# A change to a kernel

A Trainium2 kernel in raw Bass. Each change is traced through the code before it is run; then its result is given, and at the end why.

## The inputs

From the reference program:

~~~python
D_MODEL = 2048
BATCH = 1
SEQ = 256
DEPTH = 1
ATTN_WIDTH = D_MODEL // 2
ATTN_HEAD_DIM = 128
N_ATTN_HEADS = ATTN_WIDTH // ATTN_HEAD_DIM
SSM_WIDTH = D_MODEL - ATTN_WIDTH
SSM_HEAD_DIM = 64
N_SSM_HEADS = SSM_WIDTH // SSM_HEAD_DIM
N_SSM_GROUPS = 2
SSM_HEADS_PER_GROUP = N_SSM_HEADS // N_SSM_GROUPS
D_STATE = 128
SSM_CONV = 4
SSM_CHUNK = 256
SSM_CONV_CH = SSM_WIDTH + 2 * N_SSM_GROUPS * D_STATE
MOBA_BLOCK = 256
MOBA_TOPK = 3
MOBA_Q_CHUNK = 32
REL_BUCKETS = 32
REL_MAX_DIST = 128
FFN_DIM = 5632
FFN_CONV = 3
IN_COLS = 3 * ATTN_WIDTH + 2 * SSM_WIDTH + 2 * N_SSM_GROUPS * D_STATE + N_SSM_HEADS
EPS = 1e-6
D_MIX = D_MODEL
D_RWKV = D_MIX // 2
RWKV_HEAD = 64
RWKV_HEADS = D_RWKV // RWKV_HEAD
D_POOL = D_MIX - D_RWKV
POOL_WINDOWS = (2, 4, 8, 16)
N_POOL_GROUPS = len(POOL_WINDOWS)
POOL_GROUP = D_POOL // N_POOL_GROUPS
DECAY_LORA = max(32, int(round(1.8 * D_RWKV ** 0.5 / 32)) * 32)
AAA_LORA = max(32, int(round(1.8 * D_RWKV ** 0.5 / 32)) * 32)
def setup_inputs(seed=0):
    out = dict(first_inputs(seed))
    for name, value in second_inputs(seed + 1).items():
        if name != "x":
            out[name + "_2"] = value
    return out
def setup_inputs(seed=0):
    import zlib
    import numpy as np
    out = dict(_drawn_inputs(seed))
    spreads = {}
    factors = {'b_ada': 3.378,
     'norm_mix_g': 2.854,
     'attn_norm_g': 4.889,
     'conv_ssm_b': 8.0,
     'd_skip': 21.514,
     'ssm_norm_g': 4.38,
     'norm_ffn_g': 3.214,
     'conv_ffn_b': 8.0,
     'b_ada_2': 3.534,
     'w2_2': 2.808,
     'a0_2': 5.474,
     'ln_x_w_2': 5.15,
     'ln_x_b_2': 33.223,
     'pool_b_2': 21.428,
     'conv_b_2': 8.0,
     'pool_scale_2': 3.737,
     'norm2_g_2': 3.203}
    for name, (base, spread) in spreads.items():
        noise = np.random.default_rng([zlib.crc32(name.encode()), seed]).standard_normal(out[name].shape)
        drawn = base * np.exp(spread * noise) if base else spread * noise
        out[name] = jnp.asarray(drawn.astype(out[name].dtype))
    for name, factor in factors.items():
        out[name] = (out[name] * factor).astype(out[name].dtype)
    return out
~~~

## The kernel

This version passes the check below. Parts that the changes do not touch are left out, as marked.

~~~python
from contextlib import ExitStack
import numpy as np
import concourse.bass as bass
from concourse import mybir
F32 = mybir.dt.float32
F32R = mybir.dt.float32r
ALU = mybir.AluOpType
ACT = mybir.ActivationFunctionType
AX_X = mybir.AxisListType.X
P = 128
D = 2048
T = 256
KT = D // P
WIDTH = 1024
HT = WIDTH // P
# ... lines 16 to 54 left out
U_KEPT = {"mid": UNITS, "end": UNITS + 2}
# ... lines 56 to 72 left out
CONSTS = [("ident", 128), ("ones", 128), ("head64", 128), ("low0", 64), ("up0", 64), ("lev", 5 * 64),
# ... lines 74 to 79 left out
def shape_constants():
# ... lines 81 to 84 left out
    put("ident", np.eye(P))
# ... lines 86 to 111 left out
class Steps:
# ... lines 113 to 119 left out
    def link(self, ins):
        self.add(ins)
        self.settle()
def build_program(nc, a, out):
    with ExitStack() as ctx:
        def sem(name):
            return ctx.enter_context(nc.semaphore(name))
        def sb(stack, name, shape, dt=F32):
            return stack.enter_context(nc.sbuf_tensor(name, shape, dt))
        with ExitStack() as under:
            w_lo = sb(under, "w_lo", [P, 4, UNIT], F32R)
# ... lines 131 to 134 left out
        with ExitStack() as under:
            rk_a = sb(under, "rk_a", [P, 4, T])
            y_raw = sb(under, "y_raw", [P, 4, T])
            pool_raw = sb(under, "pool_raw", [P, HT, T])
        x = sb(ctx, "x", [P, KT, T])
        with ExitStack() as under:
            kept_lo = sb(under, "kept_lo", [P, 2, UNIT], F32R)
        with ExitStack() as under:
# ... lines 143 to 148 stand in the diff
        with ExitStack() as under:
            x_tok = sb(under, "x_tok", [P, 2, WIDTH])
        with ExitStack() as under:
            prob_t_a = sb(under, "prob_t", [P, 4, 384])
        h_lo = sb(ctx, "h_lo", [P, KT, T], F32R)
        par = sb(ctx, "par", [P, NPAR])
        mod = sb(ctx, "mod", [P, 2 * MODS])
        gain = sb(ctx, "gain", [P, KT])
        half_shift = sb(ctx, "half_shift", [P, 1])
        ident = sb(ctx, "ident", [P, P])
        ones = sb(ctx, "ones", [P, P])
        with ExitStack() as under:
            scan_m = sb(under, "scan_m", [P, T])
            lora_wa = sb(under, "lora_wa", [P, 2, P])
        rstd = sb(ctx, "rstd", [P, 2, T])
        with ExitStack() as under:
            prod = sb(under, "prod", [P, 2, T])
        tmp = sb(ctx, "tmp", [P, 4, T])
        ps = ctx.enter_context(nc.psum_tensor("ps", [P, 8, 512], F32))
        with ExitStack() as s:
            first_raw = sb(s, "first_raw", [P, 4, D])
        with ExitStack() as s:
            hid_hi = sb(s, "hid_hi", [P, 2 * FFN_A, T], F32R)
            hid_lo = sb(s, "hid_lo", [P, 2 * FFN_A, T], F32R)
            conv_y = sb(s, "conv_y", [P, 2, 4, T])
# ... lines 174 to 182 stand in the diff
            v_tok = sb(s, "v_tok", [P, 2, WIDTH])
            tri = sb(s, "tri", [P, T])
            bias_row = sb(s, "bias_row", [HEADS, 384])
            relb = sb(s, "relb", [HEADS, BUCKETS])
            with ExitStack() as t:
                bias = [sb(t, "bias", [P, 4, T]), bias_b]
                logit = [sb(t, "logit", [P, 4, 384]), logit_b]
                prob_t = [prob_t_a, prob_t_b]
                att_m = [sb(t, f"att_m{b}", [P, 8]) for b in range(2)]
                att_s = [sb(t, f"att_s{b}", [P, 8]) for b in range(2)]
                att_r = [sb(t, f"att_r{b}", [P, 8]) for b in range(2)]
            with ExitStack() as t:
                dtcs = sb(t, "dtcs", [SSM_HEADS, 2, T])
                dt_tok = sb(t, "dt_tok", [P, 4, SSM_HEADS])
                with ExitStack() as v:
# ... lines 198 to 200 left out
        with ExitStack() as s:
# ... lines 202 to 206 left out
            ka1 = sb(s, "ka1", [P, HT])
# ... lines 208 to 210 left out
            with ExitStack() as t:
                pool_w = sb(t, "pool_w", [P, 2, 4, T])
                pool_t2 = sb(t, "pool_t2", [P, HT, T])
                pool_t = sb(t, "pool_t", [P, HT, T])
                recip = sb(t, "recip", [P, 4, T])
                u_pool = sb(t, "u_pool", [P, HT, T])
            with ExitStack() as t:
# ... lines 218 to 232 left out
        cs_rows = nc.dram_tensor("cs_rows", [SSM_HEADS, T], F32, kind="Internal")
# ... lines 234 to 243 left out
        sq_ready, sq_used, var_ready, root_ready, rstd_ready = (
            sem("sq_ready"), sem("sq_used"), sem("var_ready"), sem("root_ready"), sem("rstd_ready"))
        n_t, n_hi, n_lo = sem("n_t"), sem("n_hi"), sem("n_lo")
# ... lines 247 to 252 left out
        bias_built, bias_out, bias_in = sem("bias_built"), sem("bias_out"), [sem(f"bias_in{b}") for b in range(2)]
        lora_wa_in, lora_g_in, x_out = sem("lora_wa_in"), sem("lora_g_in"), sem("x_out")
        x_back = [sem(f"x_back{i}") for i in range(3)]
        def pcol(name, j=0, n=1, rows=P):
            return par[0:rows, PCOL[name] + j:PCOL[name] + j + n]
        def at(t3, j):
            return t3[:, bass.ds(j, 1), :].rearrange("p a t -> p (a t)")
        def col(t2, j):
            return t2[:, bass.ds(j, 1)]
        def pc(name, j):
            return par[:, bass.ds(PCOL[name] + j, 1)]
        made = {}
        def S(name):
# ... lines 266 to 271 stand in the diff
        def first_pair(q):
            return (SHIFT_M, SCALE_M)[q % 2] + q // 2
        def squares(k, n):
            return conv_y[:].rearrange("p a b t -> p (a b t)")[:, 2 * T * (k % 4):2 * T * (k % 4) + n * T]
        def square_sum(n):
            return silu_g[:].rearrange("p a t -> p (a t)")[:, 0:n * T]
        def ada_after(pairs, i):
            return range(pairs - 4 + i, pairs - 3 + i) if 0 <= pairs - 4 + i < pairs else ()
# ... lines 280 to 295 left out
        def _(sp):
            def load_w(u, slot, first=False):
                if not first:
                    sp.wait_ge(units_used, u - 1)
                src = a["w_stream"][bass.ds(u, 1)].rearrange("a p n -> p (a n)")
                sp.dma_start(w_raw[:, slot], src).then_inc(w_loaded[slot], 16)
# ... lines 302 to 310 left out
            def load_first_ada(q):
                if q >= 4:
                    sp.wait_ge(ada_done, q - 3)
                src = a["ada_stream"][first_pair(q)]
                sp.dma_start(first_raw[:, q % 4], src).then_inc(first_loaded[q % 4], 16)
# ... lines 316 to 330 left out
            sp.dma_start(ident[:], a["consts"][:, CCOL["ident"]:CCOL["ident"] + P]).then_inc(con_in, 16)
# ... lines 332 to 338 left out
            sp.wait_ge(units_used, U_OUT1 + 2)
            for q in range(4):
                src = bass.AP(tensor=cs_rows, offset=4 * q * T, ap=[[0, P], [T, 4], [1, T]])
                sp.dma_start(cs_b[:, 4 * q:4 * q + 4], src).then_inc(S(f"cs_in{q}"), 16)
            units(U_OUT1 + 3, U_OUT1 + 4)
            sp.wait_ge(bias_built, 1)
            sp.dma_start(scratch.ap(), bias_row[:]).then_inc(bias_out, 16)
# ... lines 346 to 352 stand in the diff
                sp.dma_start(bias[b][:], src).then_inc(bias_in[b], 16)
            def load_kept(name, k):
                src = a["w_stream"][U_KEPT[name] + k]
                sp.dma_start(kept_raw[:, k], src).then_inc(S(f"{name}_kept_in{k}"), 16)
            units(U_OUT1 + 4, U_DN1B + 8)
            load_kept("mid", 0)
            units(U_DN1B + 8, U_DN1B + 12)
            load_kept("mid", 1)
            units(U_DN1B + 12, U_LORA + 4)
            sp.wait_ge(n_lo, N_H2 + 4)
            sp.dma_start(recip[:].rearrange("p a t -> p (a t)"), a["consts"][:, CCOL["recip"]:CCOL["recip"] + 1024]).then_inc(pool_in, 16)
            def load_lora_wa(i):
                src = a["lora_wa"][2 * i:2 * i + 2].rearrange("a p n -> p a n")
                sp.dma_start(lora_wa[:], src).then_inc(lora_wa_in, 16)
            def load_lora_g(i):
                src = a["lora_g"][2 * i:2 * i + 2].rearrange("a p k n -> p a k n")
                sp.dma_start(lora_g[:], src).then_inc(lora_g_in, 16)
            load_lora_g(0)
            sp.wait_ge(n_lo, N_POOL)
            load_lora_wa(0)
            u = U_LORA + 4
            for i in range(4):
                fifth = U_RKV + 6 * i + 10
                while u <= fifth:
# ... lines 377 to 389 left out
                    if u == U_OUT2 + 4:
                        sp.wait_ge(n_lo, N_RWKV)
                        sp.dma_start(x[:, 8:16], x_kept[:, 8:16]).then_inc(x_back[2], 16)
                        sp.wait_ge(n_lo, N_RWKV + 4)
# ... lines 394 to 409 left out
        def ssm_head(pe, mm, h):
            pe.wait_ge(S("lm"), h + 1)
            j, rows = h // 2, slice(64 * (h % 2), 64 * (h % 2) + 64)
            if h % 2 == 0 and j >= 2:
                pe.wait_ge(S("ssm_y"), j - 1)
# ... lines 415 to 440 left out
        def wkv_pe(pe, mm, pair, i):
# ... lines 442 to 444 left out
            if i == 3:
                pe.wait_ge(n_lo, N_RWKV)
# ... lines 447 to 464 left out
            for s, g, b in both:
                pe.wait_ge(S("rk"), g + 1)
                pe.wait_ge(S("v_tok"), g + 1)
# ... lines 468 to 597 left out
        def _(pe):
            mm = nc.tensor.matmul
            pe.nop().then_inc(units_used, 2)
            def stat(s, tiles=None, b=0):
                if s:
                    pe.wait_ge(var_ready, s)
# ... lines 604 to 611 left out
            def chunk(u0, e0, n0, kind, n_all=UNITS, i0=0, added=None):
                def body(c, par_):
                    pe.wait_ge(act_evac, c + (e0 + 1))
                    pe.wait_ge(dve_evac, c + (e0 + 1))
                    for i in range(i0, 4):
                        pe.wait_ge(lo_ready, 4 * c + (u0 + i + 1))
                        pe.wait_ge(n_lo, min(n0 + (16 if kind == "tile" else 4 * i + 4), n_all))
# ... lines 619 to 703 left out
            def pair(u, n, k0, first, n0=None, ks=(0, 8)):
# ... lines 705 to 708 left out
                for k in range(*ks):
                    if n0 is not None:
                        pe.wait_ge(n_lo, n0 + k + 1)
# ... lines 712 to 717 left out
            def lora_tile(i):
# ... lines 719 to 722 left out
                for k in range(KT):
                    if i == 0:
                        pe.wait_ge(n_lo, N_H2 + k + 1)
# ... lines 726 to 730 left out
            for k in range(KT):
                pe.wait_ge(n_lo, N_H1 + k + 1)
# ... lines 733 to 746 left out
            for j in range(4):
                last = nc.tensor.transpose(ps[:, 0, 16 * j:16 * j + 16], dtcs[:, j // 2, (j % 2) * P:(j % 2) * P + P],
                                           ident[0:16, 0:16])
# ... lines 750 to 753 left out
                last = mm(ps[:, 1 + g, 256:384], xbc[:, 8 + g, P:T], xbc[:, 10 + g, P:T], start=True, stop=True)
            last.then_inc(S("cb"), 1)
            for t in range(2):
                for j in range(8):
                    last = nc.tensor.transpose(ps[:, 3 + 2 * t + j // 4, (j % 4) * P:(j % 4) * P + P],
                                               xbc[:, j, t * P:t * P + P], ident[:])
            last.then_inc(S("x_turned"), 1)
# ... lines 761 to 787 stand in the diff
            chunk_runs(pe, 0, 4, OUT1, chunk(U_OUT1, OUT1, N_ATT, "cols", N_F1))
            stat(4)
            chunk_runs(pe, 0, FFN_A, UP1A, chunk(U_UP1A, UP1A, N_F1, "cols"))
            down(U_DN1A, 0, UP1B, 2 * FFN_A)
            chunk(U_UP1B, UP1B, N_F1, "cols", added=0)(0, UP1B % 2)
            pe.wait_ge(down_evac, 8)
            chunk_runs(pe, 1, FFN_B, UP1B, chunk(U_UP1B, UP1B, N_F1, "cols"))
            down(U_DN1B, FFN_A, C_LORA, 2 * FFN_B, "mid")
# ... lines 796 to 821 left out
            for i in range(HT // 2):
# ... lines 823 to 835 left out
        def wkv_act(act, A, hi_unit, evac, i):
# ... lines 837 to 844 left out
            for s, g, b in both:
                act.wait_ge(S("lora_mm"), g + 1)
                A(wk[s][:, 0], ps[:, b, 0:T], ACT.Sigmoid, bias=pcol("w0", g))
                A(wk[s][:, 2], ps[:, b + 1, 0:T], ACT.Sigmoid, bias=pcol("a0", g)).then_inc(S("gates"), 1)
            for s, g, b in both:
                act.wait_ge(S("kk"), g + 1)
                A(wtmp[s][:, 3], wk[s][:, 3], ACT.Square).then_inc(S("kk_sq"), 1)
# ... lines 852 to 854 left out
            for s, g, b in both:
                nc.scalar.copy(ar[s][:, 0], rkv_tile(i, 2, s)).then_inc(S("vc"), 1)
            hi_unit(units[2])
            for s, g, b in both:
                act.wait_ge(S("v_turned"), g + 1)
                nc.scalar.copy(tok[s][:, 2], ps[:, b + 2, T:512].rearrange("p (b t) -> p b t", b=2)).then_inc(S("v_tok"), 1)
# ... lines 861 to 863 left out
            for s, g, b in both:
                act.wait_ge(S("kk_floor"), g + 1)
                A(wtmp[s][:, 3], wtmp[s][:, 3], ACT.Ln, scale=float(2 ** LN_SHIFT)).then_inc(S("kk_ln"), 1)
            for s, g, b in both:
                act.wait_ge(S("kk_ln"), g + 1)
                A(wtmp[s][:, 3], wtmp[s][:, 3], ACT.Exp, scale=-0.5, bias=half_shift[:, 0:1]).then_inc(S("kk_rsqrt"), 1)
            for s, g, b in both:
# ... lines 871 to 873 left out
                A(wtmp[s][:, 0], wtmp[s][:, 0], ACT.Exp, scale=-EXPM05).then_inc(S("decay_exps"), 1)
# ... lines 875 to 878 left out
            for m in range(5):
                for s, g, b in both:
                    act.wait_ge(S("half"), of(i, 5, m, s))
                    nc.scalar.copy(wtmp[s][:, 2], ps[:, b + 2, 0:T]).then_inc(S("yt"), 1)
# ... lines 883 to 889 left out
                if m == 2:
                    for s, g, b in both:
                        act.wait_ge(S("mv_mm"), g + 1)
                        nc.scalar.copy(wtmp[s][:, 1], ps[:, b, 0:T]).then_inc(S("mv"), 1)
            for q in range(4):
                p = slice(64 * (q % 2), 64 * (q % 2) + 64)
                for s, g, b in both:
                    act.wait_ge(S("u_mm"), of(i, 4, q, s))
                    nc.scalar.copy(u_tok[s][p, q // 2, :], ps[p, b, P:T]).then_inc(S("u"), 1)
            if i == 2:
                act.wait_ge(n_t, N_RWKV + 4)
                act.wait_ge(units_used, U_OUT2 + 2)
                nc.scalar.copy(h_hi[:, HT:KT], pool_raw[:]).then_inc(n_hi, 8)
            for s, g, b in both:
                act.wait_ge(S("y_mm"), g + 1)
                nc.scalar.copy(wk[s][:, 0], ps[:, b + 2, 0:T]).then_inc(S("y_states"), 1)
            for s, g, b in both:
                act.wait_ge(S("y_centred"), g + 1)
                A(wtmp[s][:, 0], wk[s][:, 0], ACT.Square).then_inc(S("y_sq"), 1)
            if i == 2:
                nc.scalar.copy(h_hi[:, 0:4], y_raw[:]).then_inc(n_hi, 4)
            for s, g, b in both:
                act.wait_ge(S("y_var"), g + 1)
                A(wtmp[s][:, 1], wtmp[s][:, 1], ACT.Ln).then_inc(S("y_ln"), 1)
            for s, g, b in both:
                act.wait_ge(S("y_ln"), g + 1)
                A(wtmp[s][:, 1], wtmp[s][:, 1], ACT.Exp, scale=-0.5).then_inc(S("y_rsqrt"), 1)
            if i >= 2:
                for s, g, b in both:
                    act.wait_ge(n_t, N_RWKV + g + 1)
                    nc.scalar.copy(h_hi[:, g], wtmp[s][:, 2]).then_inc(n_hi, 1)
        @block.scalar
        def _(act):
            A = nc.scalar.activation
            act.nop().then_inc(act_evac, 2)
            def hi(c, i, u0):
# ... lines 926 to 930 left out
                nc.scalar.copy(w_hi[:, slot], w_raw[:, slot]).then_inc(hi_ready, 1)
            def hi_unit(u):
# ... lines 933 to 935 left out
                nc.scalar.copy(w_hi[:, u % 4], w_raw[:, u % 4]).then_inc(hi_ready, 1)
            def chunk_done(c, u0):
                act.wait_ge(units_used, 4 * c + (u0 + 4 + 2))
            def stat(s, tiles, dst_free):
                act.wait_ge(n_lo, dst_free)
                for k, src in enumerate(tiles):
# ... lines 942 to 944 left out
                    A(tmp[:, q % 4], src, ACT.Square).then_inc(sq_ready, 1)
            def root(s):
                act.wait_ge(var_ready, s + 1)
                A(rstd[:, s % 2], rstd[:, s % 2], ACT.Sqrt).then_inc(root_ready, 1)
            def norm(n0, dst, shifts):
                for k in range(len(shifts)):
                    act.wait_ge(n_t, n0 + k + 1)
                    A(h_hi[:, dst + k], tmp[:, (n0 + k) % 4], ACT.Identity, bias=shifts[k]).then_inc(n_hi, 1)
# ... lines 953 to 974 left out
            zero = [pcol("zero")] * KT
            act.wait_ge(c_in, 16)
            A(ada_c[:], ada_c[:], ACT.Silu).then_inc(c_ready, 1)
# ... lines 978 to 982 left out
            for k in range(KT):
                act.wait_ge(n_t, N_H1 + k + 1)
                A(h_hi[:, k], tmp[:, k % 4], ACT.Identity, bias=mod[:, SHIFT_M + k:SHIFT_M + k + 1]).then_inc(n_hi, 1)
# ... lines 986 to 988 left out
            for e in range(2):
                nc.scalar.copy(qk[:, 8 * e:8 * e + 4].rearrange("p (b a) t -> p b (a t)", b=2),
                               ps[:, 4 * e:4 * e + 2, :]).then_inc(act_evac, 1)
            def in1_evac(c, par_):
# ... lines 993 to 996 left out
                elif c < 4:
                    for i in range(4):
                        j = 4 * (c - 1) + i
                        last = A(xbc[:, j], bank(4 * par_ + i), ACT.Identity, bias=pcol("ssm_cb", j),
                                 scale=pcol("ssm_cw", 4 * j + 3))
                    last.then_inc(act_evac, 1)
                elif c < 6:
                    j = 4 * (c - 4)
                    A(z_ssm[:, j:j + 4], ps[:, 4 * par_:4 * par_ + 4, 0:T], ACT.Silu).then_inc(act_evac, 1)
                else:
                    o = 512 * (c - 6)
                    nc.scalar.copy(v_tok[:, 0, o:o + 512], ps[:, 4 * par_, :]).then_inc(act_evac, 1)
            def in1_silu(c, par_):
                if 1 <= c < 4:
                    act.wait_ge(dve_evac, c + (IN1 + 3))
                    A(xbc[:, 4 * (c - 1):4 * c], xbc[:, 4 * (c - 1):4 * c], ACT.Silu).then_inc(S("xbc_silu"), 1)
            for c in range(1, 8):
# ... lines 1014 to 1019 left out
                if c == 3:
                    act.wait_ge(S("dt_in"), 1)
                    A(sp_w[:, 1], sp_w[:, 1], ACT.Exp).then_inc(S("dt_exp"), 1)
                    act.wait_ge(par_in, 16)
                    A(sp_w[:, 4, 0:1], pcol("a_log", rows=16), ACT.Exp).then_inc(S("dt_exp"), 1)
# ... lines 1025 to 1027 left out
            def decay_diff(h):
# ... lines 1029 to 1032 left out
                for t in range(2):
                    last = A(lm[:, h % 4, 256 * t:256 + 128 * t], cs_b[:, h, 128 * t:T], ACT.Relu,
                             bias=dt_tok[:, 2 + t, h:h + 1], scale=-1.0)
                last.then_inc(S("decay_diff"), 1)
            act.wait_ge(S("dt_tok"), 1)
            decay_diff(0)
            for h in range(SSM_HEADS):
                if h + 1 < SSM_HEADS:
                    decay_diff(h + 1)
                act.wait_ge(S("decay_diff"), h + 1)
                A(lm[:, h % 4], lm[:, h % 4], ACT.Exp, scale=-1.0).then_inc(S("decay"), 1)
# ... lines 1044 to 1061 stand in the diff
            norm(N_ATT, 0, zero[:8])
            def skip_evac(u0):
                def f(c, par_):
                    act.nop().then_inc(act_evac, 1)
                return (f, none, none)
            def hidden(e0, u0, hc0, par_name):
                def taps(c, par_):
                    chunk_done(c, u0)
                    for i in range(4):
                        o = 16 * c + 4 * i + 16 * (hc0 % (FFN_A + FFN_B))
                        last = A(conv_y[:, par_, i], bank(4 * par_ + i), ACT.Identity, bias=pc(par_name, o + 3),
                                 scale=pc(par_name, o + 2))
                    last.then_inc(act_evac, 1)
                def silu(c, par_):
                    act.wait_ge(dve_evac, c + (e0 + 3))
                    A(silu_g[:], conv_y[:, par_, 0:2], ACT.Silu).then_inc(hid_silu, 1)
                def upper(c, par_):
                    act.wait_ge(hid_prod, c + (hc0 + 1))
                    nc.scalar.copy(hid_hi[:, bass.ds(2 * c, 2)], prod[:]).then_inc(hid_hi_s, 1)
                return (taps, silu, upper)
            def hi_kept(name, k):
                act.wait_ge(S(f"{name}_kept_in{k}"), 16)
                nc.scalar.copy(kept_hi[:, k], kept_raw[:, k]).then_inc(S(name + "_kept_hi"), 1)
# ... lines 1085 to 1102 left out
            norm(N_F1, 0, [mod[:, SHIFT_F + k:SHIFT_F + k + 1] for k in range(KT)])
# ... lines 1104 to 1118 left out
            A(ada_c[:], ada_c[:], ACT.Silu).then_inc(c_ready, 1)
# ... lines 1120 to 1127 left out
            def tile_squares(name, n, order):
                for k, j in enumerate(order):
# ... lines 1130 to 1135 left out
                    last = A(dst[:, 0:T], x[:, j], ACT.Square)
# ... lines 1137 to 1150 left out
            def pool_evac(j):
                g, c = 3 - j, C_POOL + j
                act.wait_ge(units_used, U_POOL + 2 * j + 4)
                nc.scalar.copy(u_pool[:, 2 * g:2 * g + 2].rearrange("p a t -> p (a t)"), ps[:, c % 2, :]).then_inc(act_evac, 1)
# ... lines 1155 to 1169 left out
            A(wa_in[0:64, :], wa_in[0:64, :], ACT.Tanh).then_inc(S("lora_act"), 1)
            A(g_in[:, 0], g_in[:, 0], ACT.Sigmoid).then_inc(S("lora_act"), 1)
            A(g_in[0:32, 1], g_in[0:32, 1], ACT.Sigmoid).then_inc(S("lora_act"), 1)
# ... lines 1173 to 1187 left out
            for j in range(8):
                hi_unit(U_OUT2 + 10 + j)
                act.wait_ge(dve_evac, OUT2 + 8 + j + 3)
                for k in (2 * j, 2 * j + 1):
                    q = sq_base[7] + k
                    act.wait_ge(sq_used, q - 3)
                    A(tmp[:, q % 4], xs[k], ACT.Square).then_inc(sq_ready, 1)
# ... lines 1195 to 1202 left out
        def wkv_dve(dve, steps, lo_unit, evac, add_half, i):
            V = nc.vector
            stt, ts, tt = V.scalar_tensor_tensor, V.tensor_scalar, V.tensor_tensor
# ... lines 1206 to 1217 left out
            for s, g, b in both:
                ts(KK[s], rkv_tile(i, 1, s), pcol("k_k", g), None, ALU.mult).then_inc(S("kk"), 1)
# ... lines 1220 to 1226 left out
            for s, g, b in both:
                tt(wtmp[s][:, 0], CS[s], LW[s], ALU.subtract).then_inc(S("cs"), 1)
# ... lines 1229 to 1231 left out
            for s, g, b in both:
                dve.wait_ge(S("kk_sum"), g + 1)
                ts(wtmp[s][:, 3], ps[:, b + 1, T:512], L2_FLOOR, None, ALU.max).then_inc(S("kk_floor"), 1)
# ... lines 1235 to 1269 left out
            for s, g, b in both:
                V.memset(state[s][:], 0.0).then_inc(S("state"), 1)
# ... lines 1272 to 1289 left out
            for s, g, b in both:
                tt(mats[s][:].rearrange("p w k j -> p w (k j)"), products(b)[:, :, 1:4].rearrange("p w k j -> p w (k j)"),
                   wk_const("mask3", 3 * CHUNK).unsqueeze(1).to_broadcast([P, 4, 3 * CHUNK]), ALU.mult).then_inc(S("masked"), 1)
# ... lines 1293 to 1334 left out
            if i == 2:
                dve.wait_ge(n_hi, N_POOL + 8)
                tt(h_lo[:, HT:KT], pool_raw[:], h_hi[:, HT:KT].bitcast(F32), ALU.subtract).then_inc(n_lo, 8)
            for s, g, b in both:
                dve.wait_ge(S("y_sq_sum"), g + 1)
                ts(wtmp[s][:, 1], ps[:, b + 1, T:512], 1.0 / 64, GN_EPS, ALU.mult, ALU.add).then_inc(S("y_var"), 1)
            if i == 2:
                dve.wait_ge(n_hi, N_RWKV + 4)
                tt(h_lo[:, 0:4], y_raw[:], h_hi[:, 0:4].bitcast(F32), ALU.subtract).then_inc(n_lo, 4)
# ... lines 1344 to 1354 left out
            for s, g, b in both:
                dve.wait_ge(n_t, N_RWKV + g + 1)
                if i >= 2:
                    dve.wait_ge(n_hi, N_RWKV + g + 1)
                    tt(h_lo[:, g], wtmp[s][:, 2], h_hi[:, g].bitcast(F32), ALU.subtract).then_inc(n_lo, 1)
                    dve.wait_ge(n_lo, N_RWKV + g + 1)
                dve.nop().then_inc(S("wk_free"), 1)
        @block.vector
        def _(dve):
            V = nc.vector
            stt, ts, tt = V.scalar_tensor_tensor, V.tensor_scalar, V.tensor_tensor
            steps = Steps(dve, dve_step)
            dve.nop().then_inc(dve_evac, 2)
            def lo(c, i, u0):
# ... lines 1369 to 1372 left out
                tt(w_lo[:, slot], w_raw[:, slot], w_hi[:, slot].bitcast(F32), ALU.subtract).then_inc(lo_ready, 1)
            def lo_unit(u):
                dve.wait_ge(hi_ready, u + 1)
                tt(w_lo[:, u % 4], w_raw[:, u % 4], w_hi[:, u % 4].bitcast(F32), ALU.subtract).then_inc(lo_ready, 1)
# ... lines 1377 to 1381 left out
            def ada_sum(pair, rows):
                stt(out=rows, in0=rows, scalar=1.0, in1=ada_c[:], op0=ALU.mult, op1=ALU.mult,
                    accum_out=col(mod, pair)).then_inc(ada_done, 1)
# ... lines 1385 to 1390 left out
            def var(s, width, b=0):
                dve.wait_ge(sq_used, sq_base[s + 1])
                ts(rstd[:, s % 2], bank(b), 1.0 / width, EPS, ALU.mult, ALU.add).then_inc(var_ready, 1)
            def inverse(s):
                dve.wait_ge(root_ready, s + 1)
                V.reciprocal(rstd[:, s % 2], rstd[:, s % 2]).then_inc(rstd_ready, 1)
                dve.wait_ge(rstd_ready, s + 1)
            def norm(n0, s, src, gains, shifts, dst):
                for k0 in range(0, len(src), 4):
                    dve.wait_ge(n_lo, n0 + k0)
                    for k in range(k0, k0 + 4):
                        stt(out=tmp[:, (n0 + k) % 4], in0=src[k], scalar=gains[k], in1=rstd[:, s % 2], op0=ALU.mult,
                            op1=ALU.mult).then_inc(n_t, 1)
                    for k in range(k0, k0 + 4):
                        dve.wait_ge(n_hi, n0 + k + 1)
                        stt(out=h_lo[:, dst + k], in0=tmp[:, (n0 + k) % 4], scalar=shifts[k],
                            in1=h_hi[:, dst + k].bitcast(F32), op0=ALU.add, op1=ALU.subtract).then_inc(n_lo, 1)
# ... lines 1408 to 1453 left out
            zero = [pcol("zero")] * KT
# ... lines 1455 to 1461 left out
            for k in range(KT):
# ... lines 1463 to 1471 left out
                if k >= 4:
                    dve.wait_ge(n_lo, N_H1 + k - 3)
# ... lines 1474 to 1477 left out
                stt(out=h_lo[:, k], in0=tmp[:, k % 4], scalar=mod[:, m], in1=h_hi[:, k].bitcast(F32), op0=ALU.add,
                    op1=ALU.subtract).then_inc(n_lo, 1)
# ... lines 1480 to 1484 left out
            def in1_evac(c, par_):
# ... lines 1486 to 1506 left out
                else:
                    o = 512 * (c - 6)
                    V.tensor_copy(v_tok[:, 1, o:o + 512], ps[:, 4 * par_ + 1, :]).then_inc(dve_evac, 1)
            def softplus(part):
                XV, EV, SV, S2 = (sp_w[:, i] for i in range(4))
                NA = sp_w[:, 4, 0:1]
                if part == 0:
                    dve.wait_ge(S("dt_exp"), 2)
                    steps.link(ts(SV, EV, 2.0, None, ALU.add))
                    steps.link(V.reciprocal(SV, SV))
                    steps.link(tt(SV, SV, EV, ALU.mult))
                    steps.link(tt(S2, SV, SV, ALU.mult))
                    steps.link(ts(EV, S2, 1.0 / 19.0, None, ALU.mult))
                elif part == 1:
                    for k in range(8, 0, -1):
                        steps.link(stt(out=EV, in0=EV, scalar=1.0 / (2 * k + 1), in1=S2, op0=ALU.add, op1=ALU.mult))
                else:
                    steps.link(stt(out=EV, in0=EV, scalar=1.0, in1=SV, op0=ALU.add, op1=ALU.mult))
                    steps.link(ts(XV, XV, 0.0, None, ALU.max))
                    steps.link(stt(out=dtcs[:, 0], in0=EV, scalar=2.0, in1=XV, op0=ALU.mult, op1=ALU.add))
                    steps.link(ts(SV, dtcs[:, 0], NA, -1.0, ALU.mult, ALU.mult))
                    steps.link(V.memset(S2, 1.0))
                    V.tensor_tensor_scan(dtcs[:, 1], S2, SV, 0.0, ALU.mult, ALU.add).then_inc(S("decays"), 1)
            pair = ADA_FIRST
            def next_ada(n=1):
                nonlocal pair
                for _ in range(n):
                    ada(pair, pair % 2)
                    pair += 1
# ... lines 1536 to 1538 left out
            for c in range(8):
                for i in range(4):
# ... lines 1541 to 1547 left out
                    next_ada(in1_ada[c][i])
# ... lines 1549 to 1554 left out
            V.tensor_copy(dt_tok[:].rearrange("p a h -> p (a h)"), ps[:, 0, 0:64]).then_inc(S("dt_tok"), 1)
# ... lines 1556 to 1562 left out
            for t in range(2):
                for f in range(2):
                    last = tt(x_tok[:, t, 512 * f:512 * f + 512].rearrange("p (h v) -> p h v", h=8),
                              ps[:, 3 + 2 * t + f, :].rearrange("p (h v) -> p h v", h=8),
                              dt_tok[:, t, 8 * f:8 * f + 8].unsqueeze(2).to_broadcast([P, 8, 64]), ALU.mult)
            last.then_inc(S("x_tok"), 1)
            def head_y(h):
                if h % 2:
                    j = h // 2
                    dve.wait_ge(S("ssm_sums"), h + 1)
                    stt(out=xbc[:, j], in0=xbc[:, j], scalar=pcol("d_skip", j), in1=bank(1 + j % 2), op0=ALU.mult,
                        op1=ALU.add).then_inc(S("ssm_y"), 1)
            steps.settle()
            for h in range(SSM_HEADS):
                dve.wait_ge(S("decay"), h + 1)
                tt(lm[:, h % 4], lm[:, h % 4], cb_t[:, h // 8], ALU.mult).then_inc(S("lm"), 1)
                if h >= 2:
                    head_y(h - 2)
                if h in HEAD_ADA:
                    next_ada()
            head_y(SSM_HEADS - 2)
            head_y(SSM_HEADS - 1)
            dve.wait_ge(S("ssm_y"), 8)
# ... lines 1586 to 1624 stand in the diff
            inverse(3)
            norm(N_ATT, 3, [qk[:, k] for k in range(HT)], [pcol("attn_g", k) for k in range(HT)], zero, 0)
            def add_to_x(u0, gate0):
                def f(c, par_):
                    chunk_done(c, u0)
                    for i in range(4):
                        last = stt(out=at(x, 4 * c + i), in0=bank(4 * par_ + i), scalar=col(mod, 4 * c + (gate0 + i)),
# ... lines 1632 to 1634 left out
            def hidden(e0, hc0, par_name):
                def taps(c, par_):
                    dve.wait_ge(act_evac, c + (e0 + 3))
                    for d in (1, 2):
                        for i in range(4):
                            o = 16 * c + 4 * i + 16 * (hc0 % (FFN_A + FFN_B))
                            last = stt(out=conv_y[:, par_, i, d:T], in0=ps[:, 4 * par_ + i, 0:T - d],
# ... lines 1642 to 1650 left out
                def rest(c, par_):
                    dve.wait_ge(hid_hi_s, c + (hc0 + 1))
                    tt(hid_lo[:, bass.ds(2 * c, 2)], prod[:], hid_hi[:, bass.ds(2 * c, 2)].bitcast(F32),
                       ALU.subtract).then_inc(hid_lo_s, 1)
                return (taps, product, rest)
            def down_by_tile(gate0, order, name, n):
# ... lines 1657 to 1661 left out
                for k, j in enumerate(order):
# ... lines 1663 to 1665 left out
                    stt(out=x[:, j], in0=ps[:, j // 2, (j % 2) * T:(j % 2) * T + T], scalar=mod[:, gate0 + j:gate0 + j + 1],
# ... lines 1667 to 1670 left out
            def lo_kept(name, k):
                dve.wait_ge(S(name + "_kept_hi"), k + 1)
                tt(kept_lo[:, k], kept_raw[:, k], kept_hi[:, k].bitcast(F32), ALU.subtract).then_inc(S(name + "_kept_lo"), 1)
# ... lines 1674 to 1746 left out
            stt(out=rstd[:, 1], in0=ps[:, 0, T:512], scalar=1.0 / D, in1=rstd[:, 1], op0=ALU.mult,
                op1=ALU.add).then_inc(var_ready, 1)
            ts(rstd[:, 0], ps[:, 0, 0:T], 1.0 / D, EPS, ALU.mult, ALU.add).then_inc(var_ready, 1)
# ... lines 1750 to 1765 left out
            def pool_group(j):
# ... lines 1767 to 1770 left out
                src, dst = u_pool, pool_t
                for m in range(g + 1):
# ... lines 1773 to 1775 left out
                    src, dst = dst, (pool_t2 if dst is pool_t else pool_t)
                steps.link(tt(dst[:, k], src[:, k], recip[:, g].unsqueeze(1).to_broadcast([P, 2, T]), ALU.mult))
                tt(u_pool[:, k], dst[:, k], u_pool[:, k], ALU.subtract).then_inc(S("pool_means"), 1)
# ... lines 1779 to 1861 left out
            ts(rstd[:, 0], bank(0), 1.0 / D, EPS, ALU.mult, ALU.add).then_inc(var_ready, 1)
# ... lines 1863 to 1867 left out
        def _(pool):
# ... lines 1869 to 1879 left out
            def load_ada(pair, slot):
                pool.wait_ge(ada_done, pair - 1)
                src = a["ada_stream"][bass.ds(pair, 1)].rearrange("a p n -> p (a n)")
                G.dma_start(ada_raw[:, slot], src).then_inc(ada_loaded[slot], 16)
# ... lines 1884 to 1977 left out
~~~

## The check

Each version is built for the chip and then run in the instruction-level simulator with its race detector on. The run must end, and the outputs must be finite and agree with the reference within bounds. A version can fail by a data race, a semaphore race, a deadlock, NaN or inf, wrong values, a read of memory that it has not written, or a refusal by the build. The simulator fills memory that was never written with NaN and refuses most reads of bytes that still belong to an earlier tile.

## Change 1, to the kernel above

~~~diff
--- before.py
+++ after.py
@@ -143,6 +143,8 @@
             kept_raw = sb(under, "kept_raw", [P, 2, UNIT])
         with ExitStack() as under:
             cs_b = sb(under, "cs_b", [P, SSM_HEADS, T])
+        with ExitStack() as under:
+            prob_t_b = sb(under, "prob_t_b", [P, 4, 384])
         h_hi = sb(ctx, "h_hi", [P, KT, T], F32R)
         with ExitStack() as under:
             kept_hi = sb(under, "kept_hi", [P, 2, UNIT], F32R)
@@ -174,9 +176,9 @@
             silu_g = sb(s, "silu_g", [P, 2, T])
         with ExitStack() as s:
             with ExitStack() as under:
+                sb(under, "xbc_heads", [P, HT, T])
                 bias_b = sb(under, "bias_b", [P, 4, T])
                 logit_b = sb(under, "logit_b", [P, 4, 384])
-                prob_t_b = sb(under, "prob_t_b", [P, 4, 384])
             xbc = sb(s, "xbc", [P, 12, T])
             z_ssm = sb(s, "z_ssm", [P, HT, T])
             qk = sb(s, "qk", [P, 16, T])
@@ -266,6 +268,7 @@
             if name not in made:
                 made[name] = sem(name)
             return made[name]
+        SCORE_BANK = (4, 5, 6, 7, 1, 2, 3, 4)
         STATS = [16, 4, 4, 8, 16, 0, 0, 16, 0]
         sq_base = [sum(STATS[:i]) for i in range(len(STATS) + 1)]
         N_H1, N_SSM, N_ATT, N_F1, N_H2, N_POOL, N_RWKV, N_F2 = 0, 16, 24, 32, 48, 64, 72, 80
@@ -346,7 +349,7 @@
             sp.wait_ge(bias_out, 16)
             for b in range(2):
                 if b:
-                    sp.wait_ge(n_lo, N_ATT)
+                    sp.wait_ge(S("ssm_gated"), 2)
                 else:
                     sp.wait_ge(S("ssm_y"), 8)
                 src = bass.AP(tensor=scratch, offset=b * 4 * 384, ap=[[1, P], [384, 4], [1, T]])
@@ -761,27 +764,34 @@
             pe.wait_ge(S("x_tok"), 1)
             for h in range(SSM_HEADS):
                 ssm_head(pe, mm, h)
+            def scores(h):
+                b = SCORE_BANK[h]
+                mm(ps[:, b, 0:T], qk[:, h, P:T], qk[:, 8 + h, :], start=True, stop=True)
+                mm(ps[:, b, T:384], qk[:, h, 0:P], qk[:, 8 + h, 0:P], start=True, stop=True).then_inc(S("scores"), 1)
+            for h in range(4):
+                scores(h)
+            pe.wait_ge(S("ssm_y"), 8)
+            for h in range(4, 7):
+                scores(h)
             stat(1)
             stat(2)
-            pe.wait_ge(n_lo, N_ATT)
-            for b in range(2):
-                for i in range(4):
-                    h = 4 * b + i
-                    mm(ps[:, h, 0:T], qk[:, h, P:T], qk[:, 8 + h, :], start=True, stop=True)
-                    last = mm(ps[:, h, T:384], qk[:, h, 0:P], qk[:, 8 + h, 0:P], start=True, stop=True)
-                last.then_inc(S("scores"), 1)
+            pe.wait_ge(S("scores_read"), 1)
+            scores(7)
+            pe.wait_ge(S("scores_read"), 2)
             for b in range(2):
                 pe.wait_ge(S("probs"), b + 1)
+                if b:
+                    pe.wait_ge(var_ready, 3)
                 for i in range(4):
                     for j, src in enumerate((256, 0, 128)):
-                        last = nc.tensor.transpose(ps[:, 4 * b + i, j * P:j * P + P], logit[b][:, i, src:src + P], ident[:])
+                        last = nc.tensor.transpose(ps[:, 4 - 4 * b + i, j * P:j * P + P], logit[b][:, i, src:src + P], ident[:])
                 last.then_inc(S("probs_turned"), 1)
             for b in range(2):
                 pe.wait_ge(S("prob_t"), b + 1)
                 for i in range(4):
-                    h = 4 * b + i
-                    mm(ps[:, h, 0:T], v_tok[:, 0, h * P:h * P + P], prob_t[b][:, i, 0:T], start=True, stop=False)
-                    last = mm(ps[:, h, P:T], v_tok[:, 1, h * P:h * P + P], prob_t[b][:, i, T:384], start=False, stop=True)
+                    h, o = 4 * b + i, 4 - 4 * b + i
+                    mm(ps[:, o, 0:T], v_tok[:, 0, h * P:h * P + P], prob_t[b][:, i, 0:T], start=True, stop=False)
+                    last = mm(ps[:, o, P:T], v_tok[:, 1, h * P:h * P + P], prob_t[b][:, i, T:384], start=False, stop=True)
                 last.then_inc(S("pv"), 1)
             pe.wait_ge(S("att_out"), 2)
             stat(3)
@@ -1044,18 +1054,38 @@
             for g in range(2):
                 act.wait_ge(S("ssm_gated"), g + 1)
                 stat(1 + g, [xbc[:, 4 * g + k] for k in range(4)], N_H1 + 16)
+            def exps(b):
+                act.wait_ge(S("logits"), b + 1)
+                for q, (o, n) in enumerate(((0, T), (T, P))):
+                    for i in range(4):
+                        last = A(logit[b][:, i, o:o + n], logit[b][:, i, o:o + n], ACT.Exp, bias=att_m[b][:, 4 * q + i:4 * q + i + 1],
+                                 accum_out=att_s[b][:, 4 * q + i:4 * q + i + 1])
+                last.then_inc(S("exps"), 1)
+            def scaled(b):
+                act.wait_ge(S("att_r"), b + 1)
+                for q, (o, n) in enumerate(((0, T), (T, P))):
+                    for i in range(4):
+                        last = A(logit[b][:, i, o:o + n], logit[b][:, i, o:o + n], ACT.Identity, bias=pcol("zero"),
+                                 scale=att_r[b][:, 4 * q + i:4 * q + i + 1])
+                last.then_inc(S("probs"), 1)
+            def turned(b):
+                act.wait_ge(S("probs_turned"), b + 1)
+                nc.scalar.copy(prob_t[b][:], ps[:, 4 - 4 * b:8 - 4 * b, 0:384]).then_inc(S("prob_t"), 1)
+            def attended(b):
+                act.wait_ge(S("pv"), b + 1)
+                nc.scalar.copy(qk[:, 4 * b:4 * b + 4], ps[:, 4 - 4 * b:8 - 4 * b, 0:T]).then_inc(S("att_out"), 1)
+            exps(0)
+            exps(1)
             for g in range(2):
                 root(1 + g)
-            norm(N_SSM, HT, zero[:8])
-            for b in range(2):
-                act.wait_ge(S("logits"), b + 1)
-                A(logit[b][:], logit[b][:], ACT.Exp).then_inc(S("exps"), 1)
-            for b in range(2):
-                act.wait_ge(S("probs_turned"), b + 1)
-                nc.scalar.copy(prob_t[b][:], ps[:, 4 * b:4 * b + 4, 0:384]).then_inc(S("prob_t"), 1)
-            for b in range(2):
-                act.wait_ge(S("pv"), b + 1)
-                nc.scalar.copy(qk[:, 4 * b:4 * b + 4], ps[:, 4 * b:4 * b + 4, 0:T]).then_inc(S("att_out"), 1)
+            scaled(0)
+            scaled(1)
+            turned(0)
+            norm(N_SSM, HT, zero[:4])
+            turned(1)
+            attended(0)
+            norm(N_SSM + 4, HT + 4, zero[:4])
+            attended(1)
             act.wait_ge(S("att_out"), 2)
             stat(3, [qk[:, k] for k in range(HT)], N_ATT)
             root(3)
@@ -1586,39 +1616,36 @@
             for g in range(2):
                 tt(xbc[:, 4 * g:4 * g + 4], xbc[:, 4 * g:4 * g + 4], z_ssm[:, 4 * g:4 * g + 4],
                    ALU.mult).then_inc(S("ssm_gated"), 1)
-            next_ada()
+            def logits(b):
+                dve.wait_ge(bias_in[b], 16)
+                for i in range(4):
+                    h = 4 * b + i
+                    dve.wait_ge(S("scores"), h + 1)
+                    o = SCORE_BANK[h]
+                    stt(out=logit[b][:, i, 0:T], in0=ps[:, o, 0:T], scalar=P ** -0.5, in1=bias[b][:, i, ::-1],
+                        op0=ALU.mult, op1=ALU.add)
+                    last = stt(out=logit[b][:, i, T:384], in0=ps[:, o, T:384], scalar=P ** -0.5,
+                               in1=bias[b][:, i, 127::-1], op0=ALU.mult, op1=ALU.add)
+                last.then_inc(S("scores_read"), 1)
+                dve.wait_ge(S("scores_read"), b + 1)
+                V.tensor_reduce(att_m[b][:, 0:4], logit[b][:, :, 0:T], AX_X, ALU.max)
+                steps.link(V.tensor_reduce(att_m[b][:, 4:8], logit[b][:, :, T:384], AX_X, ALU.max))
+                ts(att_m[b][:], att_m[b][:], -1.0, None, ALU.mult).then_inc(S("logits"), 1)
+            def inverse_sums(b):
+                dve.wait_ge(S("exps"), b + 1)
+                V.reciprocal(att_r[b][:], att_s[b][:]).then_inc(S("att_r"), 1)
+            logits(0)
+            logits(1)
             var(1, 512)
             var(2, 512)
+            next_ada()
+            inverse_sums(0)
+            next_ada()
+            inverse_sums(1)
             inverse(1)
             inverse(2)
             norm(N_SSM, 1, [xbc[:, k] for k in range(4)], [pcol("ssm_g", k) for k in range(4)], zero, HT)
             norm(N_SSM + 4, 2, [xbc[:, 4 + k] for k in range(4)], [pcol("ssm_g", 4 + k) for k in range(4)], zero, HT + 4)
-            next_ada()
-            for b in range(2):
-                dve.wait_ge(S("scores"), b + 1)
-                dve.wait_ge(bias_in[b], 16)
-                for i in range(4):
-                    h = 4 * b + i
-                    stt(out=logit[b][:, i, 0:T], in0=ps[:, h, 0:T], scalar=P ** -0.5, in1=bias[b][:, i, ::-1],
-                        op0=ALU.mult, op1=ALU.add)
-                    last = stt(out=logit[b][:, i, T:384], in0=ps[:, h, T:384], scalar=P ** -0.5,
-                               in1=bias[b][:, i, 127::-1], op0=ALU.mult, op1=ALU.add)
-                steps.link(last)
-                V.tensor_reduce(att_m[b][:, 0:4], logit[b][:, :, 0:T], AX_X, ALU.max)
-                steps.link(V.tensor_reduce(att_m[b][:, 4:8], logit[b][:, :, T:384], AX_X, ALU.max))
-                for q, (o, n) in enumerate(((0, T), (T, P))):
-                    last = tt(logit[b][:, :, o:o + n], logit[b][:, :, o:o + n],
-                              att_m[b][:, 4 * q:4 * q + 4].unsqueeze(2).to_broadcast([P, 4, n]), ALU.subtract)
-                last.then_inc(S("logits"), 1)
-            for b in range(2):
-                dve.wait_ge(S("exps"), b + 1)
-                V.tensor_reduce(att_s[b][:, 0:4], logit[b][:, :, 0:T], AX_X, ALU.add)
-                steps.link(V.tensor_reduce(att_s[b][:, 4:8], logit[b][:, :, T:384], AX_X, ALU.add))
-                steps.link(V.reciprocal(att_r[b][:], att_s[b][:]))
-                for q, (o, n) in enumerate(((0, T), (T, P))):
-                    last = tt(logit[b][:, :, o:o + n], logit[b][:, :, o:o + n],
-                              att_r[b][:, 4 * q:4 * q + 4].unsqueeze(2).to_broadcast([P, 4, n]), ALU.mult)
-                last.then_inc(S("probs"), 1)
             next_ada(2)
             assert pair == 64
             var(3, WIDTH)
~~~

### Trace

1. The hunks in order.
   - Allocation A: `prob_t_b` (4·384·4 = 6144 B) moves under `h_hi`, at tiles 0 to 5.
   - Allocation B: `xbc_heads` (8 KiB) pads the `under` block. `bias_b` then lies on `xbc` tiles 8 to 11, and `logit_b` on `z_ssm` tiles 0 to 5.
   - `SCORE_BANK = (4, 5, 6, 7, 1, 2, 3, 4)` is added.
   - SP: the `bias_b` load waits on `ssm_gated` 2 instead of `n_lo` N_ATT.
   - PE: scores go head by head into `SCORE_BANK`. Seven come before `stat(1)` and `stat(2)`, the eighth after them. The transposes and PV products use banks 4 to 7 for b=0 and 0 to 3 for b=1.
   - ACT: exps with a bias and `accum_out`, scaling, and the copies interleaved with `norm(N_SSM)`.
   - DVE: `logits(0)`, `logits(1)`, then `var(1)`, `var(2)`, the ada sums, reciprocals, inverses and norms.

2. Allocation A. Is `h_hi[:, 0:6]` live when `turned(1)` writes `prob_t_b`? `cs_b` covers all of `h_hi`. It is read by ACT in `decay_diff`, earlier on the same queue, and those reads lead through `decay`, `lm`, PE and `ssm_y` to later waits. `norm(N_SSM, HT, ...)` and `norm(N_SSM + 4, HT + 4, ...)` write tiles 8 to 15 only. `norm(N_ATT, 0, ...)` writes tiles 0 to 7, but it follows `attended(1)`, whose `act.wait_ge(S("pv"), b + 1)` asks for 2, when PE has read `prob_t[1]`. Closed.

3. Allocation B. `bias_b` starts 8 KiB in, where `xbc[:, 8:12]` begins. PE reads of those tiles in the printed lines precede the heads. The load waits on `ssm_gated` 2, which DVE reaches only after `dve.wait_ge(S("ssm_y"), 8)`, and that depends on `ssm_sums` 16. `logit_b` begins at 12 KiB, the start of `z_ssm`, and takes 6 of its 8 KiB. The two gating multiplies are the printed readers of `z_ssm`. `logits(1)` waits `bias_in[1]` at 16, whose DMA waited for `ssm_gated` 2, so both reads are complete. `xbc` tiles 0 to 7 stay whole for the squares and the norm. Closed by the changed SP wait.

4. Score banks. Heads 0 to 3 write banks 4, 5, 6, 7. The earlier `x_turned` data in banks 3 to 6 was read by DVE before `x_tok`, on which PE waited. `head_y` reads `bank(1 + j % 2)`, banks 1 and 2. Heads 4 and 5 write banks 1 and 2 after `pe.wait_ge(S("ssm_y"), 8)`, so those reads have ended. Head 6 writes bank 3. Head 7 returns to bank 4 after `scores_read` 1, when DVE has read heads 0 to 3. The body of `ssm_head` is left out, so its other banks cannot be listed. Each score's second `start=True` clears bits, not data, over the bank, as the Trainium skill's PSUM page states; nothing accumulates in the first half afterwards.

5. Score counts. `scores(h)` increments once, on its second matmul, so `scores` is h+1 after head h. `dve.wait_ge(S("scores"), h + 1)` asks for 1 to 4 in `logits(0)` and 5, 6, 7, 8 in `logits(1)`. The total of 8 matches.

6. When does PE issue head 7? The PE order is `scores(0..3)`, wait `ssm_y` 8, `scores(4..6)`, `stat(1)`, `stat(2)`, wait `scores_read` 1, `scores(7)`. The body of `stat` opens with `if s: pe.wait_ge(var_ready, s)`. So `stat(1)` asks for `var_ready` 1 and `stat(2)` asks for 2.

7. Who brings `var_ready` to 2? `var(s, ...)` increments it once per statistic. `root(s)` waits for `s + 1`, so `root(1)` takes 2 as the sign that `var(1)` ran. The new `pe.wait_ge(var_ready, 3)` likewise stands for `var(2)`. Hence value 1 is `var(0)` and value 2 is `var(1, 512)`. The later increments in print belong to later statistics, behind this place on the DVE queue.

8. Where is `var(1, 512)` on DVE? The order is the gating multiplies, `logits(0)`, `logits(1)`, `var(1, 512)`, `var(2, 512)`. Run by hand:
   - `logits(0)` sees `scores` 4 and `bias_in[0]` 16, finishes, and leaves `scores_read` 1 and `logits` 1.
   - `logits(1)` at i = 0, 1, 2 needs `scores` 5, 6, 7, which PE supplied before `stat(1)`.
   - At i = 3, h = 7, it needs `scores` 8.
   - `stat(1)` passes with `var_ready` 1 and the four squares ACT makes from `xbc[:, 0:4]`.
   - `stat(2)` waits for `var_ready` 2 with the semaphore at 1.

   PE therefore cannot reach `scores(7)` until DVE runs `var(1)`, and DVE cannot reach `var(1)` until PE runs `scores(7)`.

9. Can ACT or SP break the cycle? ACT makes the squares for statistics 1 and 2, runs `exps(0)` on `logits` 1, then stops in `exps(1)` on `logits` 2. It increments `var_ready` in no printed line. SP has loaded `bias_b`, since `ssm_gated` 2 was reached. In the old order DVE ran `var(1)` and `var(2)` directly after gating and one ada sum, and all scores came later, so this wait was met. The left-out rest of `stat` comes after its wait and cannot lift it. The cycle holds on every schedule.

10. The remaining places.
   - `next_ada` calls: removed 1 + 1, added 1 + 1, with `next_ada(2)` kept, so `pair == 64` still holds.
   - `exps` uses bias `att_m`, which DVE negated, and gives exp(logit − max). `accum_out` writes an SBUF column, and the ScalarE page allows an accumulator output.
   - `scaled` multiplies by `att_r` after `att_r` b+1. Its wait also follows the exps, since `inverse_sums` waited on `exps`.
   - `turned` reads banks 4 to 7 for b = 0 and 0 to 3 for b = 1, matching `4 - 4 * b + i`. Bank 0 is guarded by `var_ready` 3. Banks 1 to 4 are guarded by `scores_read` 2.
   - In `logits`, the reductions wait for `scores_read` b+1, and the negation follows a linked reduce on the same queue.

   None of these gives an earlier failure.

11. Weighing. The memory moves, banks and counts close on the printed waits. The one certain fault is the PE and DVE cycle: `stat(2)` needs `var_ready` 2 from `var(1, 512)`, which stands behind `dve.wait_ge(S("scores"), 8)`, which needs `scores(7)`, which stands behind `stat(2)`. No race or bad read is found before that point, so the forecast is that the run stops there with PE, DVE and ACT all waiting.

Verdict before the run: it deadlocks (chance of passing: 3 in 100).

### Result

The version deadlocked.

~~~text
DeadlockException: Deadlock detected!
simulate(): machine quiescent with 30 timeline(s) still parked — deadlock:
  core 0 I-12783: parked on SemWait { wait: SyncWait { sync_type: semaphore, id: 232, ant_name: Some("logits"), wait_mode: sem_ge_imm, wait_value: Some(2), wait_reg: None }, receive_overhead_ns: 8 }
  core 0 I-15628: parked on SemWait { wait: SyncWait { sync_type: semaphore, id: 174, ant_name: Some("scores"), wait_mode: sem_ge_imm, wait_value: Some(8), wait_reg: None }, receive_overhead_ns: 7 }
[cut]
~~~

## Trying a fix

Step 8 found this cycle. In the message, `scores` at 8 is DVE's wait in `logits(1)` for head 7, and `logits` at 2 is ACT's in `exps(1)`. PE's own line is cut. `scores(7)` has to precede `stat(2)`, whose `var_ready` 2 comes from `var(1, 512)`.

~~~diff
--- before.py
+++ after.py
@@ -775,7 +775,7 @@
                 scores(h)
             stat(1)
-            stat(2)
             pe.wait_ge(S("scores_read"), 1)
             scores(7)
+            stat(2)
             pe.wait_ge(S("scores_read"), 2)
             for b in range(2):
~~~

`scores_read` 1 needs only heads 0 to 3 and the first bias. Head 7 then completes `scores` 8, `logits(1)` ends, `var(1, 512)` gives `var_ready` 2, and `stat(2)` runs. Bank 4 is still guarded, bank 0 still waits for `var(1, 512)`, and all counts stay the same. The remaining risk is a race behind the old stop, in the new banks or moved buffers; the printed waits cover those, so a pass is likely. Chance of passing: 85 in 100.

The patched version passed the check.

The run confirms that no deadlock, race or wrong value is left in the simulator; the patched version was not run on a chip. The patch cures the fault, moves no DVE work and keeps every wait and the whole intent of the change. One claim is too strong: "`scores(7)` has to precede `stat(2)`". By the code, moving `var(1, 512)` before `logits(1)` would also break the cycle; that was not run. "The printed waits cover those" is too strong as well: most of the body of `ssm_head` is left out, so the printed waits do not show that its banks are free when heads 0 to 3 are scored.

## Why change 1 failed

The rule that decides comes from the code: each engine meets the waits of its own program in order, so an increment that stands behind a wait that is never met never arrives. Before the change, `var(1, 512)` and `var(2, 512)` came before any DVE wait on `scores`.

A chip would hang too: the Trainium skill's page on debugging hangs lists an unsatisfiable set of semaphore waits as a cause.

The trace in hindsight. The forecast was right. Step 8 decided it, with the counts of steps 5 to 7, and the message confirms the DVE and ACT waits that steps 8 and 9 predicted.

Step 7 inferred that `var(0)` gave the first increment, in lines left out; the deadlock and the pass agree with it. Step 4 left the other banks of `ssm_head` open. Step 10 rested on `steps.link`, whose `add` and `settle` are left out, for the negation after the reduces. The patched version keeps the memory moves, score banks and reduces, so its pass settles those doubts for the simulator only.

To carry over. When work is reordered on two engines that wait on each other, write both engines' orders side by side, with the waits inside helpers such as `stat`. Check that no wait needs an increment that the other engine makes only after consuming a product that stands behind that same wait.
